# A change to a kernel

A Trainium2 kernel in raw Bass. Each change is traced through the code before it is run; then its result is given, and at the end why.

## The inputs

From the reference program:

~~~python
D_MODEL = 1024
BATCH = 1
SEQ = 256
DEPTH = 2
N_MEM = 256
RMS_EPS = 1e-6
N_SUBNORMS = 6
ML_HEADS = 4
ML_QK_DIM = D_MODEL // 2 // ML_HEADS
ML_V_DIM = D_MODEL // ML_HEADS
ML_CHUNK = 64
ML_GATE_CAP = 15.0
ML_IN_WIDTH = 2 * ML_HEADS * ML_QK_DIM + 2 * D_MODEL + 2 * ML_HEADS
SB_HEADS = 16
SB_HEAD_DIM = D_MODEL // SB_HEADS
SB_BLOCK = 128
XA_HEADS = 4
XA_HEAD_DIM = D_MODEL // XA_HEADS
D_FF = -(-8 * D_MODEL // (3 * 256)) * 256
N_ML_LAYERS = (DEPTH + 1) // 2
N_SB_LAYERS = DEPTH // 2
DEPTH_2 = 1
CHUNK = 64
Q_BLOCK = 128
EPS = 1e-6
HG_HEADS = 4
HG_DK = 128
HG_DV = 128
HG_WIDTH = HG_HEADS * HG_DK
FOX_HEADS = 8
FOX_DH = 64
FOX_WIDTH = FOX_HEADS * FOX_DH
MEM_HEADS = 4
MEM_DH = 128
MEM_WIDTH = MEM_HEADS * MEM_DH
N_BRANCH = 3
D_FF_2 = 2816
CONV_W = 3
IN_SPLITS = (HG_WIDTH, HG_WIDTH, HG_WIDTH, HG_WIDTH,
             FOX_WIDTH, FOX_WIDTH, FOX_WIDTH, FOX_HEADS,
             MEM_WIDTH, N_BRANCH * D_MODEL)
_drawn_inputs = setup_inputs
def setup_inputs(seed=0):
    out = dict(first_inputs(seed))
    for name, value in second_inputs(seed + 1).items():
        if name != "x":
            out[name + "_2"] = value
    return out
def setup_inputs(seed=0):
    import zlib
    import numpy as np
    out = dict(_drawn_inputs(seed))
    spreads = {}
    factors = {'ml_head_gain': 2.983,
     'mem_2': 2.677,
     'norm_mix_g_2': 8.0,
     'norm_mem_g_2': 8.0,
     'hgrn_lb_logits_2': 8.0,
     'hgrn_norm_g_2': 8.0,
     'fox_f_bias_2': 8.0,
     'fox_q_norm_g_2': 8.0,
     'fox_k_norm_g_2': 8.0,
     'mem_q_norm_g_2': 8.0,
     'mem_k_norm_g_2': 8.0,
     'norm_ffn_g_2': 8.0,
     'ffn_conv_b_2': 27.442}
    for name, (base, spread) in spreads.items():
        noise = np.random.default_rng([zlib.crc32(name.encode()), seed]).standard_normal(out[name].shape)
        drawn = base * np.exp(spread * noise) if base else spread * noise
        out[name] = __import__('jax').numpy.asarray(drawn.astype(out[name].dtype))
    for name, factor in factors.items():
        out[name] = (out[name] * factor).astype(out[name].dtype)
    return out
~~~

## The kernel

This version passes the check below. Parts that the changes do not touch are left out, as marked.

~~~python
from contextlib import ExitStack
import concourse.bass as bass
from concourse import mybir
ALU = mybir.AluOpType
ACT = mybir.ActivationFunctionType
AX = mybir.AxisListType
F32 = mybir.dt.float32
BF16 = mybir.dt.bfloat16
F32R = mybir.dt.float32r
U8 = mybir.dt.uint8
EPS = 1e-6
BIG = -1.0e30
D = 1024
NT = 2
FF = 2816
FT = FF // 128
NJ = FT // 2
NRAW = 3
NSP = 4
NAMES = """
K_act K_dve V_act V_dve act_step constants dve_step f_act f_cols f_conv f_first f_gate f_hi f_lo f_prod
f_tap2 f_up fb_in fx_e fx_m fx_p fx_pa fx_pd fx_s fx_t fx_v g1_in g2_in g3_in gains gains_T gate gb_in h_A
h_A01m h_cp h_d h_e h_f h_m1 h_m2 h_n h_o h_q h_r h_sq h_z half_sq heads_T heads_a heads_d heads_n hg_act
# ... lines 24 to 30 stand in the diff
SHARED = {
        "constants": (("mhalf", 1), ("ident", 1), ("identb", 1), ("sel", 2), ("masks", 3), ("ones", 2), ("levels", 1), ("v_ones",
        1), ("am0", 1)),
        "ml_act": (("mlq1", 1), ("ml_ig", 1), ("ml_fg", 1), ("ml_lf", 1), ("mlk1", 1), ("ml_em", 1), ("lb_exp", 1)),
        "ml_dve": (("mlq0", 1), ("ml_u", 2), ("mlk0", 1), ("ml_a", 1), ("ml_d", 1), ("ml_ng", 1), ("ml_acol", 1),
        ("lb_e", 1)),
        "m2_act": (("mk_act", 1), ("mv_act", 1), ("h_ln", 1), ("hi_act", 1), ("fq_act", 1), ("fk_act", 1), ("h_A01",
        1), ("f_ln", 1), ("fv_act", 2), ("mq_act", 1)),
        "m2_dve": (("mk_dve", 1), ("mv_dve", 1), ("h_k", 1), ("h_G", 1), ("hi_dve", 1), ("fq_dve", 1), ("fk_dve", 1),
        ("f_u", 1), ("f_min", 1), ("f_c", 1), ("f_ng", 1), ("f_gq", 1), ("f_cc", 1), ("mq_dve", 1)),
        "heads_T": (("ya_T", 4), ("fqT_T", 4), ("fkT_T", 4), ("mkT_T", 4), ("mqT_T", 4)),
        "heads_a": (("fqT_a", 2), ("fkT_a", 2), ("mkT_a", 2), ("mqT_a", 2)),
        "heads_d": (("fqT_d", 2), ("fkT_d", 2), ("mkT_d", 2), ("mqT_d", 2)),
        "heads_n": (("fq_n", 2), ("fk_n", 2), ("mq_n", 2), ("mk_n", 2)),
}
class Piece:
    def __init__(self, n, of, raw, hi, lo):
        self.n, self.of, self.raw, self.hi, self.lo = n, of, raw, hi, lo
class Narrow(Piece):
    def __init__(self, n, of, raw, both, hi, lo):
        super().__init__(n, of, raw, hi, lo)
        self.both = both
class Chunk:
    def __init__(self, n, src, view, pieces, tm_no, cut):
        self.n, self.src, self.view, self.pieces, self.tm_no, self.cut = n, src, view, pieces, tm_no, cut
        self.end = pieces[-1].n + 1
class Rows:
    def __init__(self, h, l, sem, need):
        self.h, self.l, self.sem, self.need, self.met = h, l, sem, need, 0
class Tiles:
    def __init__(self, tiles):
        self.tiles = tiles
    def __getitem__(self, i):
        return self.tiles[i[1]][:, i[2]]
def build_program(nc, I, out):
    ctx = ExitStack()
    with ctx:
        def sb(name, shape, dt=F32):
            return ctx.enter_context(nc.sbuf_tensor(name, shape, dt))
        ps = ctx.enter_context(nc.psum_tensor("ps", [128, 8, 512], F32))
        raw = sb("raw", [128, NRAW, 2048])
        whi = sb("whi", [128, NSP, 1024], F32R)
        wlo = sb("wlo", [128, NSP, 1024], F32R)
        xr = sb("xr", [128, NT, D])
        xn = sb("xn", [128, NT, D])
        RR = sb("RR", [128, 11264], F32R)
        Kx = sb("Kx", [128, 8, 256])
        Vx = sb("Vx", [128, NT, D])
        grow = sb("grow", [128, 4, D])
        ident = sb("ident", [128, 128])
        identb = sb("identb", [128, 128], BF16)
        mInc = sb("mInc", [128, 128], BF16)
        mStr = sb("mStr", [128, 128], BF16)
        mRow = sb("mRow", [128, 128], BF16)
        selr = sb("selr", [128, 8], F32R)
        lvl = sb("lvl", [128, 8, 128], U8)
# ... lines 87 to 128 left out
        def chunk(name, src, cut):
# ... lines 130 to 139 left out
            if cols == 8:
                p = len(pieces)
                both = whi[:, p % NSP, :].rearrange("p (k c) -> p k c", c=128)
                if cut == "g":
                    parts = [both[:, :, b:b + 64].rearrange("p k (g c) -> p k g c", g=2)[:, :, :, 0:4] for b in (0, 64)]
                    v = view.rearrange("p k (g c) -> p k g c", g=2)
                else:
                    parts, v = [both[:, :, b:b + 8] for b in (0, 32)], view
                mine.append(Narrow(p, n, v, both, *parts))
                pieces.append(mine[-1])
                views = []
            for v in views:
                p, k, c = len(pieces), v.shape[1], v.shape[2]
                mine.append(Piece(p, n, v, whi[:, p % NSP, 0:k * c].rearrange("p (k c) -> p k c", c=c),
                                  wlo[:, p % NSP, 0:k * c].rearrange("p (k c) -> p k c", c=c)))
# ... lines 155 to 205 left out
        for name, c in (("sbq2", 512), ("sbk2", 1536), ("sbq3", 768), ("sbk3", 1792)):
# ... lines 207 to 232 left out
        def end(name):
            return C[name].end
        S = {}
        for name in NAMES.split():
            S[name] = ctx.enter_context(nc.semaphore(name))
        before = {}
# ... lines 239 to 243 left out
        def at(name, n):
            return S[name], before.get(name, 0) + n
# ... lines 246 to 270 left out
        qT = reg(0, 2048).rearrange("p (k t) -> p k t", k=8)
        kT = reg(2048, 2048).rearrange("p (k t) -> p k t", k=8)
# ... lines 273 to 311 left out
        def tensor_program(pe):
# ... lines 313 to 384 left out
            def gate_rows(name, X, bank):
# ... lines 386 to 388 left out
                for k in range(8):
                    pe.matmul(o, p.both[:, k, :], X.h[:, k, :], start=k == 0, stop=False)
                    t = pe.matmul(o, p.both[:, k, :], X.l[:, k, :], start=False, stop=k == 7)
# ... lines 392 to 544 left out
            pe.wait_ge(*at("identb", 1))
            pe.wait_ge(*at("sel", 2))
            pe.wait_ge(*at("masks", 3))
            pe.wait_ge(*at("ml_ng", 1))
            for h in (1, 2, 3, 0):
# ... lines 550 to 554 left out
                pe.matmul(ps[:, b, 0:128], identb[:, :], mInc[:, :], start=True, stop=False, skip_group_check=True)
                pe.matmul(ps[:, b, 256:384], identb[:, :], mInc[:, :], start=False, stop=False, skip_group_check=True)
                sel = selr[:, h:h + 1].to_broadcast([128, 128])
                pe.matmul(ps[:, b, 0:256], sel, lg, start=False, stop=False, skip_group_check=True)
                pe.matmul(ps[:, b, 256:384], sel, lg[:, 128:256], start=False, stop=True,
                          skip_group_check=True).then_inc(S["ml_log"], 1)
# ... lines 561 to 580 left out
            tm("mlo1a", X, 0, 8, (3, 0), ("mlv_dve", 2))
            tm("mlo1b", X, 4, 8, (3, 0))
            M = Rows(memTh, memTl, S["m_lo"], [k + 1 for k in range(8)])
            pe.wait_ge(S["m_lo"], 8)
            pe.wait_ge(*at("v_ones", 1))
            for h in range(4):
                pe.matmul(ps[:, 4 + h, 0:257], DP[:, h, 0:128], V4[:, 0, h, 0:257], start=True, stop=True).then_inc(S["ml_num"], 1)
            pe.wait_ge(S["ml_og"], 2)
            keys(0, 0, 1, M)
            pe.wait_ge(S["ml_hs"], 1)
            for h in range(4):
                pe.matmul(ps[:, 4 + h, 0:257], DP[:, h, 128:256], V4[:, 0, h, 0:257], start=True, stop=False)
                pe.matmul(ps[:, 4 + h, 0:257], DP[:, h, 256:384], V4[:, 1, h, 0:257], start=False, stop=True).then_inc(S["ml_num"], 1)
            keys(0, 1, 2, M)
            pe.wait_ge(S["ml_og"], 4)
            keys(0, 2, 3, M)
            pe.wait_ge(S["ml_hs"], 2)
            values(0, 0, "a", M)
            pe.wait_ge(S["K_dve"], 2)
            pe.wait_ge(S["K_act"], 1)
            turn(xn, 8, "ml_z", (1, 2), (0, 1, 2, 3), "z_T")
            values(0, 0, "b", M)
            O = Rows(XTh, XTl, S["z_lo"], [k + 1 for k in range(8)])
            pe.wait_ge(S["z_lo"], 3)
            out_chunk("mlw", 0, O, ("z_lo", 7))
            out_chunk("mlw", 1, O, ("z_lo", 8))
            out_chunk("mlw", 2, O)
            out_chunk("mlw", 3, O)
            keys(0, 3, 5, M)
            pe.wait_ge(S["V_dve"], 1)
            pe.wait_ge(S["V_act"], 1)
            values(0, 1, "a", M)
            X = norm_rows(1)
            values(0, 1, "b", M)
            cross_attention(0, X, {})
            pe.wait_ge(S["xe"], 4)
            keys(1, 0, 4, M)
            keys(1, 1, 5, M)
            X = norm_rows(2)
            keys(1, 2, 6, M)
            pe.wait_ge(S["K_dve"], 3)
            pe.wait_ge(S["K_act"], 3)
            feed_forward(0, X)
            values(1, 0, "a", M)
            tm_tile("V1_0b", M, 4, 8, 6, 0)
            X = norm_rows(3)
            tm_tile("V1_0b", M, 4, 8, 7, 1)
            sb_O = Rows(Tiles([Hr[i // 2][:, i % 2, :] for i in range(6)] + [XTh[:, 6, :], XTh[:, 7, :]]),
                        Tiles([Hr[i // 2][:, 2 + i % 2, :] for i in range(6)] + [XTl[:, 6, :], XTl[:, 7, :]]),
                        S["sb_lo"], [k // 2 + 1 for k in range(8)])
            def sb_scores(p):
                if p >= 2:
                    pe.wait_ge(S["sb_c"], p - 1)
                if p % 2 == 0:
                    pe.wait_ge(S["sb_q"], p // 2 + 1)
# ... lines 636 to 645 stand in the diff
                    m.then_inc(S["sb_z"], 1)
            def sb_turn(p):
                pe.wait_ge(S["sb_a"], p + 1)
                for h in range(2):
                    for j in range(3):
                        c = slice(128 * j, 128 * j + 128)
                        m = pe.transpose(ps[:, 4 + 2 * (p % 2) + h, c], Sp[p % 3][:, h, c], ident[:, :])
                m.then_inc(S["sb_t"], 1)
            def sb_values(p):
                c = 256 * (p % 2)
                pe.wait_ge(S["sb_c"], p + 1)
                if p % 4 == 0:
                    pe.wait_ge(S["sbv_dve"], p // 4 + 1)
                    pe.wait_ge(S["sbv_act"], p // 4 + 1)
                if p in (2, 4):
                    pe.wait_ge(S["sb_lo"], p // 2)
                for h in range(2):
                    o = ps[64 * h:64 * h + 64, 3 if p < 6 else 4, :]
                    d = 128 * p + 64 * h
                    pe.matmul(o[:, c:c + 256], Vs[:, 0, d:d + 64], Aw[p % 2][:, h, 0:256], start=True, stop=False,
                              skip_group_check=True)
                    m = pe.matmul(o[:, c + 128:c + 256], Vs[:, 1, d:d + 64], Aw[p % 2][:, h, 256:384], start=False,
                                  stop=True, skip_group_check=True)
                m.then_inc(S["sb_v"], 1)
            pe.wait_ge(X.sem, X.need[2])
            fm("sbq0", X, 0)
            fm("sbk0", X, 1)
            fm("sbq1", X, 2)
            pe.wait_ge(S["V_dve"], 3)
            pe.wait_ge(S["V_act"], 3)
            sb_scores(0)
            fm("sbk1", X, 0)
            tm_tile("sbv0a", X, 0, 8, 1, 0)
            sb_scores(1)
            pe.wait_ge(S["sb_q"], 2)
            tm_tile("sbv0a", X, 0, 8, 2, 1)
            sb_turn(0)
            tm_tile("sbv0b", X, 4, 8, 1, 0)
            tm_tile("sbv0b", X, 4, 8, 2, 1)
            sb_scores(2)
            fm_piece("sbq2", X, 0, 0)
            sb_turn(1)
            sb_values(0)
            fm_piece("sbq2", X, 0, 1)
            sb_values(1)
            fm_piece("sbk2", X, 1, 0)
            sb_scores(3)
            fm_piece("sbk2", X, 1, 1)
            sb_turn(2)
            fm_piece("sbq3", X, 2, 0)
            sb_values(2)
            fm_piece("sbq3", X, 2, 1)
            sb_scores(4)
            pe.wait_ge(S["sb_q"], 3)
            fm_piece("sbk3", X, 0, 0)
# ... lines 701 to 705 left out
            pe.wait_ge(S["sb_q"], 4)
# ... lines 707 to 711 left out
            pe.wait_ge(S["sbv_dve"], 2)
# ... lines 713 to 724 left out
            pe.wait_ge(S["sb_lo"], 3)
# ... lines 726 to 844 left out
            def fox_pair(g, j):
                n = 2 * g + j
                both = [(ps[:, 4 + 2 * j + i, :], slice(64 * i, 64 * i + 64)) for i in range(2)]
                for i, (o, r) in enumerate(both):
                    sel = selr[:, 2 * n + i:2 * n + i + 1].to_broadcast([128, 128])
                    pe.matmul(o[:, 0:128], identb[:, :], mRow[:, :], start=True, stop=False, skip_group_check=True)
                    pe.matmul(o[:, 256:384], identb[:, :], mRow[:, :], start=False, stop=False, skip_group_check=True)
                    pe.matmul(o[:, 0:128], sel, lg[:, 0:128], start=False, stop=False, skip_group_check=True)
                    pe.matmul(o[:, 128:384], sel, lg, start=False, stop=False, skip_group_check=True)
                for o, r in both:
                    m = pe.matmul(o[:, 0:128], fqT[r, n, 0:128], fkT[r, n, 0:128], start=False, stop=False, skip_group_check=True)
                m.then_inc(S["fx_s"], 1)
                for o, r in both:
                    m = pe.matmul(o[:, 128:384], fqT[r, n, 128:256], fkT[r, n, :], start=False, stop=True, skip_group_check=True)
# ... lines 859 to 865 left out
            def fox_values(g):
                pe.wait_ge(S["fx_pa"], 2 * g + 2)
                pe.wait_ge(S["fx_pd"], 2 * g + 2)
                for h4 in range(4):
                    h, c = 4 * g + h4, 256 * (h4 // 2)
                    o = ps[64 * (h % 2):64 * (h % 2) + 64, 4, :]
                    pe.matmul(o[:, c:c + 256], fv[:, 0, 64 * h:64 * h + 64], PTf[:, h4, 0:256], start=True, stop=False,
                              skip_group_check=True)
                    m = pe.matmul(o[:, c + 128:c + 256], fv[:, 1, 64 * h:64 * h + 64], PTf[:, h4, 256:384], start=False,
                                  stop=True, skip_group_check=True)
# ... lines 876 to 986 left out
        def scalar_program(act):
            made = [0]
            own = [0]
            def hi_to(n):
                while made[0] < min(n, len(pieces)):
# ... lines 992 to 996 left out
                    if p.n >= NSP:
                        act.wait_ge(S["w_used"], p.n - NSP + 1)
                    act.activation(p.hi, p.raw, ACT.Copy).then_inc(S["w_hi"], 1)
                    made[0] += 1
            def past(name):
                hi_to(end(name) + NSP)
# ... lines 1003 to 1121 left out
            hi_to(end("mlk0") - 1 + NSP)
# ... lines 1123 to 1161 left out
                    if t or h:
                        act.wait_ge(S["h_sq"], 4 * t + h)
                    act.activation(sq[:, 0:256], heads(xn[:, t, :], 4)[:, h, :], ACT.Square,
                                   accum_out=h_st[t][0][:, h:h + 1]).then_inc(S["h_sq"], 1)
                if not t:
                    past("K0_0")
            past("K0_1")
            act.wait_ge(S["w_used"], end("K0_1"))
            act.activation(Kx[:, 2:4, :], two(ps[:, 2, :]), ACT.Copy).then_inc(S["K_act"], 1)
            past("K0_2")
            past("V0_0a")
            g = gain2(8)
            for k in range(8):
                b, half = half_bank(k, (0, 1, 2, 3))
                act.wait_ge(S["z_T"], k + (1 if half else 3))
                if half:
                    act.wait_ge(S["z_lo"], k - 1)
                act.activation(XTh[:, k, :], ps[:, b, 256 * half:256 * half + 256], ACT.Copy,
                               scale=g[:, k:k + 1]).then_inc(S["z_hi"], 1)
            past("V0_0b")
            evac(Vx[:, 1, 0:512], "V0_0b", 7, "V_act")
            past("mlw2")
            post_squares(0, ("tm_first", C["mlw3"].tm_no), ("w_used", end("mlw3")))
            past("mlw3")
            squares(1)
            past("K0_3")
            act.wait_ge(S["w_used"], end("K0_3"))
            act.activation(Kx[:, 6:8, :], two(ps[:, 5, :]), ACT.Copy).then_inc(S["K_act"], 1)
            past("V0_1a")
            norm_hi(1, gain1(0, 2))
            past("V0_1b")
            evac(Vx[:, 1, 512:1024], "V0_1b", 7, "V_act")
            cross_attention(0, {})
            post_squares(1, ("tm_first", C["xo0_3"].tm_no), ("w_used", end("xo0_3")))
            past("xo0_3")
            squares(2)
            past("K1_0")
            past("K1_1")
            act.wait_ge(S["w_used"], end("K1_1"))
            act.activation(Kx[:, 2:4, :], two(ps[:, 5, :]), ACT.Copy).then_inc(S["K_act"], 1)
            norm_hi(2, gain1(0, 4))
            past("K1_2")
            feed_forward(0)
            post_squares(2, ("f_first", 1), ("w_used", end(f"d0_{NJ - 1}")))
            past(f"d0_{NJ - 1}")
            act.preload_act_table_set("natural_log_exp_and_others")
            squares(3)
            past("V1_0a")
            norm_hi(3, gain1(1, 0))
            evac(Vx[:, 1, 0:512], "V1_0b", 7, "V_act")
            past("V1_0b")
            def sb_q(c):
                past(f"sbq{c}")
                act.wait_ge(S["w_used"], end(f"sbq{c}"))
                act.activation(qT[:, 2 * c:2 * c + 2, :], two(ps[:, (0, 2, 0, 2)[c], :]), ACT.Copy,
# ... lines 1217 to 1223 stand in the diff
            def sb_exps(p):
                act.wait_ge(S["sb_w"], p + 1)
                act.activation(Sp[p % 3], Sp[p % 3], ACT.Exp).then_inc(S["sb_a"], 1)
            def sb_out(n):
                act.wait_ge(S["sb_v"], 2 * n + 2)
                act.activation(Oh2[n], two(ps[:, 3 if n < 3 else 4, :]), ACT.Copy).then_inc(S["sb_hi"], 1)
            sb_q(0)
            past("sbk0")
            sb_q(1)
            sb_logs(0)
            past("sbk1")
            sb_exps(0)
            sb_logs(1)
            past("sbv0a")
            sb_exps(1)
            past("sbv0b")
            evac(Vs[:, 1, 0:512], "sbv0b", 2, "sbv_act")
            sb_logs(2)
            hi_to(end("sbq2") - 1 + NSP)
            sb_exps(2)
            sb_q(2)
            sb_out(0)
            hi_to(end("sbk2") - 1 + NSP)
            sb_logs(3)
            past("sbk2")
            hi_to(end("sbq3") - 1 + NSP)
            sb_exps(3)
            sb_logs(4)
            sb_q(3)
            past("sbk3")
            sb_exps(4)
            sb_out(1)
            sb_logs(5)
            past("sbv1a")
            sb_exps(5)
            past("sbv1b")
            evac(Vs[:, 1, 512:1024], "sbv1b", 2, "sbv_act")
            sb_logs(6)
            hi_to(end("K1_3") - 1 + NSP)
            sb_exps(6)
            past("K1_3")
            act.wait_ge(S["w_used"], end("K1_3"))
            act.activation(Kx[:, 6:8, :], two(ps[:, 1, :]), ACT.Copy).then_inc(S["K_act"], 1)
            sb_out(2)
            sb_logs(7)
            past("sbo0")
            sb_exps(7)
            past("sbo1")
            hi_to(end("sbo2") - 1 + NSP)
            sb_out(3)
            past("sbo2")
            post_squares(3, ("tm_first", C["sbo3"].tm_no), ("w_used", end("sbo3")))
            past("sbo3")
            squares(4)
            past("V1_1a")
# ... lines 1279 to 1469 left out
        def vector_program(dve):
            made = [0]
            own = [0]
            def lo_to(n):
                while made[0] < min(n, len(pieces)):
                    p = pieces[made[0]]
                    if p.n == 2:
                        dve.wait_ge(S["lo_first"], 1)
                    if p.n != 1:
                        dve.wait_ge(S["w_hi"], p.n + 1)
                        dve.tensor_tensor(p.lo, p.raw, p.hi.bitcast(F32), ALU.subtract).then_inc(S["w_lo"], 2 if p.n == 2 else 1)
                    made[0] += 1
            def past(name):
                lo_to(end(name) + NSP)
# ... lines 1484 to 1512 left out
            def post_add(i):
                for t in range(NT):
# ... lines 1515 to 1520 left out
                    dve.scalar_tensor_tensor(xr[:, t, :], xn[:, t, :], pa_st[i][t][2], xr[:, t, :], ALU.mult,
                                             ALU.add).then_inc(S["resid"], 1)
# ... lines 1523 to 1528 left out
            def soft(l, h, scale):
# ... lines 1530 to 1536 left out
                dve.tensor_tensor(P, P, ri.unsqueeze(2).to_broadcast([128, 2, 256]), ALU.mult).then_inc(S["xp"], 1)
# ... lines 1538 to 1556 left out
            def feed_forward(f):
                for j in range(NJ):
                    e = NJ * f + j + 1
                    bg, bu = up_banks(f, j)
                    if f == 2 and j == 0:
                        lo_to(end(f"g{f}_{j}") - 1 + NSP)
                    dve.wait_ge(S["w_used"], end(f"g{f}_{j}"))
                    dve.tensor_reduce(two(f_sum[j % 2]), ps[:, bg:bg + 2, :].rearrange("p b (a t) -> p b t a", a=2), AX.X, ALU.add).then_inc(S["f_gate"], 1)
                    past(f"g{f}_{j}")
                    if f == 2:
                        a4, tmp = two(f_sum[j % 2]), two(f_tmp[j % 2])
                        dve.wait_ge(S["f_tap2"], j + 1)
                        for i in range(2):
                            k = 2 * j + i
                            dve.wait_ge(S["dve_step"], step(dve.scalar_tensor_tensor(
                                tmp[:, i, 1:256], a4[:, i, 0:255], taps(1, k), tmp[:, i, 1:256], ALU.mult, ALU.add)))
                            c = dve.scalar_tensor_tensor(tmp[:, i, 2:256], a4[:, i, 0:254], taps(0, k), tmp[:, i, 2:256],
                                                         ALU.mult, ALU.add)
                        c.then_inc(S["f_conv"], 1)
                    dve.wait_ge(S["w_used"], end(f"u{f}_{j}"))
                    dve.tensor_reduce(two(f_prod[j % 2]), ps[:, bu:bu + 2, :].rearrange("p b (a t) -> p b t a", a=2), AX.X, ALU.add).then_inc(S["f_up"], 1)
# ... lines 1578 to 1590 left out
            lo_to(2)
            norm_lo(0, gain1(0, 0))
            lo_to(4)
# ... lines 1594 to 1599 left out
            for g, dst in ((32, fg), (0, ig)):
                dve.wait_ge(S["dve_step"], step(dve.tensor_scalar(dst, ps[g:g + 4, 2, 0:256], gb[g:g + 4, 0:1], None, ALU.add)))
                dve.tensor_tensor(dst, ps[64 + g:68 + g, 2, 0:256], dst, ALU.add).then_inc(S["ml_u"], 1)
# ... lines 1603 to 1606 left out
            dve.wait_ge(S["dve_step"], step(dve.tensor_tensor_scan(spc, onesf[0:4, :], fg, 0.0, ALU.mult, ALU.add)))
            dve.scalar_tensor_tensor(av, ig, 15.0, spc, ALU.mult, ALU.add).then_inc(S["ml_a"], 1)
# ... lines 1609 to 1641 left out
            dve.wait_ge(S["dve_step"], step(dve.tensor_tensor(lb_sum, lb_e[:, 0:4], lb_e[:, 4:8], ALU.add)))
            dve.wait_ge(S["dve_step"], step(dve.reciprocal(lb_sum, lb_sum)))
            dve.wait_ge(S["dve_step"], step(dve.tensor_tensor(lb, lb_e[:, 0:4], lb_sum, ALU.mult)))
            bounds = step(dve.tensor_scalar(oml, lb, -1.0, 1.0, ALU.mult, ALU.add))
            past("mlo0b")
            past("mlo1b")
            for t in range(NT):
                dn, rd, dm = den_st[t]
                hs = heads(xn[:, t, :], 4)
                dve.wait_ge(S["ml_num"], 4 * t + 4)
                dve.wait_ge(S["dve_step"], step(dve.tensor_copy(dn, ps[:, 4:8, 256:257].rearrange("p h o -> p (h o)"))))
                dve.wait_ge(*at("ml_em", 1))
                dve.wait_ge(S["dve_step"], step(dve.scalar_tensor_tensor(dm, dn, -1.0, emc[:, 8 * t + 4:8 * t + 8],
                                                                         ALU.mult, ALU.max)))
                dve.wait_ge(S["dve_step"], step(dve.tensor_tensor(dn, dn, dm, ALU.max)))
                dve.wait_ge(S["dve_step"], step(dve.reciprocal(rd, dn)))
                dve.tensor_tensor(hs, ps[:, 4:8, 0:256], rd.unsqueeze(2).to_broadcast([128, 4, 256]),
                                  ALU.mult).then_inc(S["ml_hs"], 1)
                dve.wait_ge(S["h_r"], t + 1)
                dve.wait_ge(S["ml_og"], 4)
                for h in range(4):
                    z = dve.scalar_tensor_tensor(hs[:, h, :], hs[:, h, :], h_st[t][2][:, h:h + 1],
                                                 og[:, t, 256 * h:256 * h + 256], ALU.mult, ALU.mult)
                z.then_inc(S["ml_z"], 1)
                if not t:
                    past("K0_0")
                    dve.wait_ge(*at("levels", 1))
                    pair(Kx[:, 0:2, :], "K0_0", 1, "K_dve")
            past("K0_2")
            pair(Kx[:, 4:6, :], "K0_2", 3, "K_dve")
            past("V0_0a")
            g = gain2(8)
            for k in range(8):
                b, half = half_bank(k, (0, 1, 2, 3))
                rest(XTh[:, k, :], XTl[:, k, :], b, half, g[:, k:k + 1], "z_hi", k + 1, "z_lo")
            past("V0_0b")
            first_tile(Vx[:, 0, 0:512], "V0_0b", 6, "V_dve")
            past("mlw2")
            post_add(0)
            past("mlw3")
            normed(1)
            past("K0_3")
            past("V0_1a")
            norm_lo(1, gain1(0, 2))
            past("V0_1b")
            first_tile(Vx[:, 0, 512:1024], "V0_1b", 6, "V_dve")
            cross_attention(0, {})
            post_add(1)
            past("xo0_3")
            normed(2)
            past("K1_0")
            pair(Kx[:, 0:2, :], "K1_0", 4, "K_dve")
            past("K1_1")
            norm_lo(2, gain1(0, 4))
            past("K1_2")
            pair(Kx[:, 4:6, :], "K1_2", 6, "K_dve")
            feed_forward(0)
            post_add(2)
            past(f"d0_{NJ - 1}")
            normed(3)
            past("V1_0a")
            first_tile(Vx[:, 0, 0:512], "V1_0b", 6, "V_dve")
            norm_lo(3, gain1(1, 0))
            past("V1_0b")
# ... lines 1706 to 1711 stand in the diff
                dve.wait_ge(S["dve_step"], step(dve.scalar_tensor_tensor(s, ps[:, b:b + 2, 0:384], 0.0, s, ALU.max, ALU.add)))
                for h in range(2):
                    z = step(dve.tensor_tensor_scan(s[:, h, ::-1], within, s[:, h, ::-1], 0.0, ALU.mult, ALU.add))
                dve.wait_ge(S["dve_step"], z)
                dve.tensor_tensor(s, ps[:, b:b + 2, 0:384], s, ALU.subtract).then_inc(S["sb_w"], 1)
            def sb_turned(p):
                b = 4 + 2 * (p % 2)
                dve.wait_ge(S["sb_t"], p + 1)
                dve.tensor_copy(Aw[p % 2], ps[:, b:b + 2, 0:384]).then_inc(S["sb_c"], 1)
            def sb_rest(n):
                dve.wait_ge(S["sb_hi"], n + 1)
                dve.tensor_tensor(Ol2[n], two(ps[:, 3 if n < 3 else 4, :]), Oh2[n].bitcast(F32), ALU.subtract).then_inc(S["sb_lo"], 1)
            past("sbq0")
# ... lines 1725 to 1759 stand in the diff
            sb_turned(7)
            past("sbo1")
            lo_to(end("sbo2") - 1 + NSP)
            sb_rest(3)
            past("sbo2")
            post_add(3)
            past("sbo3")
            normed(4)
            gain_columns(2)
            past("V1_1a")
            norm_lo(4, gain1(1, 2))
            first_tile(Vx[:, 0, 512:1024], "V1_1b", 6, "V_dve")
            mem_normed(1)
            past("V1_1b")
            cross_attention(1, {0: lambda: mem_lo(1, 0, gain2(24)), 1: lambda: mem_lo(1, 1, gain2(24))})
            post_add(4)
            past("xo1_3")
            normed(5)
            past("mka")
            first_tile(mk[:, 0, :], "mkb", 6, "mk_dve")
            norm_lo(5, gain1(1, 4))
            past("mkb")
            feed_forward(1)
            post_add(5)
            past(f"d1_{NJ - 1}")
            normed(6)
            past("mva")
            first_tile(mv[:, 0, :], "mvb", 6, "mv_dve")
            norm_lo(6, gain2(16))
            past("mvb")
            past("hf1")
            dve.wait_ge(S["dve_step"], bounds)
            for h in range(4):
                dve.wait_ge(S["h_f"], h // 2 + 1)
                f = dve.tensor_scalar(hf[:, h, :], hf[:, h, :], oml[:, h:h + 1], lb[:, h:h + 1], ALU.mult, ALU.add)
            dve.wait_ge(S["dve_step"], step(f))
            dve.tensor_scalar(hk, hf, -1.0, 1.0, ALU.mult, ALU.add).then_inc(S["h_k"], 1)
            dve.wait_ge(*at("h_ln", 1))
            for h in range(4):
                for t in range(NT):
                    G = dve.tensor_tensor_scan(hG[:, h, 128 * t:128 * t + 128], onesf[:, 0:128],
                                               hf[:, h, 128 * t:128 * t + 128], 0.0, ALU.mult, ALU.add)
            G.then_inc(S["h_G"], 1)
            kflat, gflat = reg(2048, 1024), reg(3072, 1024)
            def decayed(i):
                L = 1 << i
                kq, gr = KQ[i % 2], gflat.rearrange("p (b c) -> p b c", c=2 * L)
                dve.wait_ge(*at("h_G", 1))
                if i >= 2:
                    dve.wait_ge(S["h_A"], i)
                dve.tensor_tensor(kq.rearrange("p (b c) -> p b c", c=2 * L), gr,
                                  gr[:, :, L - 1:L].to_broadcast([128, 512 // L, 2 * L]), ALU.subtract).then_inc(S["h_d"], 1)
                dve.wait_ge(S["h_e"], 2 * i + 1)
                dve.tensor_tensor(early(kq, L), early(kq, L), early(kflat, L), ALU.mult).then_inc(S["h_m1"], 1)
            def kept(j, i):
                b = 4 + 2 * (j % 2)
                dve.wait_ge(S["h_A"], j + 1)
                if j == 0:
                    dve.wait_ge(*at("am0", 1))
                    dve.wait_ge(*at("levels", 1))
                    dve.copy_predicated(Am, lvl[:, 7, :].unsqueeze(1).to_broadcast([128, 8, 128]),
# ... lines 1821 to 1824 left out
                dve.copy_predicated(Am.rearrange("p g (b h l) -> p g b h l", h=2, l=1 << i)[:, :, :, 1, :],
                                    mask.unsqueeze(1).to_broadcast([128, 8, 64 >> i, 1 << i]),
                                    ps[:, b, :].rearrange("p (g b l) -> p g b l", g=8, l=1 << i)).then_inc(S["h_cp"], 1)
            def head_sums(n):
                src, nh = hn_src[n]
                for t in range(NT):
                    dve.wait_ge(S["hn_sq"], 2 * n + t + 1)
                    dve.tensor_reduce(hn_st[n][t][0], heads(sqa[n][:, 512 * t:512 * t + 512], nh), AX.X,
                                      ALU.add).then_inc(S["hn_ss"], 1)
            def head_scaled(n, done):
                src, nh = hn_src[n]
                for t in range(NT):
                    dve.wait_ge(S["hn_r"], 2 * n + t + 1)
                    x = heads(src[:, t, :], nh)
                    dve.tensor_tensor(x, x, hn_st[n][t][2].unsqueeze(2).to_broadcast([128, nh, 512 // nh]),
# ... lines 1840 to 1869 left out
            dve.tensor_tensor(kq7[:, :, 0, :], G4[:, :, 0, :], G4[:, :, 0, 127:128].to_broadcast([128, 4, 128]),
# ... lines 1871 to 1879 left out
            dve.wait_ge(S["dve_step"], step(dve.tensor_scalar(fl, ps[0:8, 0, 0:256], gb[0:8, 2:3], None, ALU.add)))
            dve.tensor_tensor(fl, ps[32:40, 0, 0:256], fl, ALU.add).then_inc(S["f_u"], 1)
# ... lines 1882 to 1885 left out
            dve.tensor_reduce(ho_st[0][0], heads(KQ[0][:, 0:512], 4), AX.X, ALU.add).then_inc(S["ho_ss"], 1)
            dve.wait_ge(*at("f_ln", 1))
            dve.wait_ge(S["dve_step"], step(dve.scalar_tensor_tensor(fl, fl, 0.0, fc, ALU.min, ALU.subtract)))
            dve.tensor_tensor_scan(fc, onesf[0:8, :], fl, 0.0, ALU.mult, ALU.add).then_inc(S["f_c"], 1)
            dve.wait_ge(S["ho_sq"], 2)
            dve.tensor_reduce(ho_st[1][0], heads(KQ[0][:, 512:1024], 4), AX.X, ALU.add).then_inc(S["ho_ss"], 1)
            for t in range(NT):
                o = KQ[0][:, 512 * t:512 * t + 512]
                dve.wait_ge(S["ho_r"], t + 1)
                dve.tensor_tensor(heads(o, 4), heads(ps[:, 6 + t, :], 4), ho_st[t][2].unsqueeze(2).to_broadcast([128, 4, 128]),
# ... lines 1896 to 1926 left out
            def fox_max(g):
# ... lines 1928 to 1930 left out
                for t in range(NT):
                    m, fcol = mx[:, 4 * t:4 * t + 4], fcc[:, 8 * t + 4 * g:8 * t + 4 * g + 4]
                    dve.wait_ge(S["dve_step"], step(dve.tensor_reduce(m, ps[:, 4:8, cols[t]], AX.X, ALU.max)))
                    dve.wait_ge(S["dve_step"], step(dve.tensor_tensor(m, m, fcol, ALU.add)))
                    dve.tensor_tensor(m, fcol, m, ALU.subtract).then_inc(S["fx_m"], 1)
            def fox_scaled(g):
# ... lines 1937 to 1939 left out
                for t in range(NT):
                    dve.tensor_tensor(Pf[:, :, cols[t]], Pf[:, :, cols[t]],
                                      ri[:, 4 * t:4 * t + 4].unsqueeze(2).to_broadcast([128, 4, 128 * (t + 1)]),
# ... lines 1943 to 2007 left out
            def half_add(t, half):
                c, name = slice(512 * half, 512 * half + 512), ("mo2", "mo3")[half]
                dve.wait_ge(*((S["w_used"], end(name)) if t else (S["tm_first"], C[name].tm_no)))
                dve.tensor_tensor(xr[:, t, c], xr[:, t, c], ps[:, 2 * t + half, :], ALU.add).then_inc(S["mo_add"], 1)
# ... lines 2012 to 2019 left out
            half_add(0, 1)
            normed(7, (0,))
            half_add(1, 0)
            tile_lo(0, gain2(32), range(4))
            half_add(1, 1)
            tile_lo(0, gain2(32), range(4, 8))
            normed(7, (1,))
            lo_to(end("mo2") - 1 + NSP)
            tile_lo(1, gain2(32), range(8))
            past("mo3")
            feed_forward(2)
            for t in range(NT):
                for half in range(2):
                    c = slice(512 * half, 512 * half + 512)
                    dve.wait_ge(S["f_first"], 3 + 2 * t + half)
                    dve.tensor_tensor(xr[:, t, c], xr[:, t, c], ps[:, 2 * t + half, :], ALU.add).then_inc(S["resid"], 1)
        def gpsimd_program(pool):
            own = [0]
            def step(i):
                own[0] += 1
                i.then_inc(S["pool_step"], 1)
                return own[0]
            def rstd(stat3, n, cnt, sem, need, done):
                ss, m, r = stat3
                pool.wait_ge(*at(sem, need))
                pool.wait_ge(S["pool_step"], step(pool.tensor_scalar(m, ss, 1.0 / cnt, EPS, ALU.mult, ALU.add)))
                pool.tensor_tensor(r, m, mhalf[:, 0:n], ALU.pow).then_inc(S[done], 1)
            def norm(no):
                for t in range(NT):
                    rstd(n_st[no][t], 1, D, "n_sq", 2 * no + t + 1, "n_r")
            def mem_norm(i):
                for t in range(NT):
                    rstd(m_st[i][t], 1, D, "m_sq", 2 * i + t + 1, "m_r")
            def post_norm(i):
                for t in range(NT):
                    rstd(pa_st[i][t], 1, D, "pa_sq", 2 * i + t + 1, "pa_r")
            def load_row(i):
                pool.dma_start(grow[:, i % 4, :],
                               I["norm_gains"][i // 3, 2 * (i % 3) + 1, :].partition_broadcast(128)).then_inc(S[f"row_in{i}"], 16)
            def head_norm(n):
                nh = hn_src[n][1]
                for t in range(NT):
                    rstd(hn_st[n][t], nh, 512 // nh, "hn_ss", 2 * n + t + 1, "hn_r")
            pool.memset(ident[:, :], 0.0)
            z = step(pool.memset(identb[:, :], 0.0))
            pool.memset(mhalf[:, :], -0.5).then_inc(S["mhalf"], 1)
            pool.wait_ge(S["pool_step"], z)
            pool.affine_select(ident[:, :], ident[:, :], [[-1, 128]], ALU.not_equal, 1.0, base=0,
                               channel_multiplier=1).then_inc(S["ident"], 1)
            pool.wait_ge(*at("mhalf", 1))
            norm(0)
            second = pieces[1]
            pool.wait_ge(S["w_hi"], 2)
            pool.tensor_tensor(second.lo, second.raw, second.hi.bitcast(F32), ALU.subtract).then_inc(S["lo_first"], 1)
            pool.affine_select(identb[:, :], identb[:, :], [[-1, 128]], ALU.not_equal, 1.0, base=0,
# ... lines 2075 to 2081 stand in the diff
            z = step(pool.memset(within, 1.0))
            pool.memset(onesf[:, :], 1.0).then_inc(S["ones"], 1)
            pool.wait_ge(S["pool_step"], z)
            pool.memset(within.rearrange("p (a c) -> p a c", c=128)[:, ::2, 0:1], 0.0).then_inc(S["ones"], 1)
            lf = Kx[:, 0:4, :].rearrange("p a (i t) -> p (a i) t", t=128)
            z = step(pool.memset(lf, 0.0))
            pool.wait_ge(S["pool_step"], z)
            for i in range(7):
                L = 1 << i
                v = late(lf[:, i, :], L)
                pool.wait_ge(S["pool_step"], step(pool.memset(v, 1.0)))
                pool.wait_ge(S["pool_step"], step(pool.affine_select(
                    v, v, [[-2 * L, 64 // L], [0, L]], ALU.is_ge, 0.0, base=0, channel_multiplier=1)))
                step(pool.affine_select(v, v, [[2 * L, 64 // L], [0, L]], ALU.is_ge, 0.0, base=L - 1, channel_multiplier=-1))
            z = step(pool.affine_select(lf[:, 7, :], lf[:, 7, :], [[-1, 128]], ALU.not_equal, 1.0, base=0, channel_multiplier=1))
            pool.wait_ge(S["pool_step"], z)
            pool.tensor_copy(lvl[:, :, :], lf).then_inc(S["levels"], 1)
            row = 0
            for nm in ("mem_norm_gain", "ml_head_gain", "norm_mix_g_2", "norm_mem_g_2", "norm_ffn_g_2"):
                v = I[nm] if nm == "mem_norm_gain" else I[nm].rearrange("o d -> (o d)")
                pool.dma_start(grows[row:row + 8, 1, :], v.rearrange("(k p) -> k p", p=128)).then_inc(S["g2_in"], 16)
                row += 8
            pool.dma_start(grows[40:48, 1, :], I["hgrn_lb_logits_2"].rearrange("l (k p) -> (l k) p", p=128)).then_inc(S["g2_in"], 16)
            pool.dma_start(grows[48:49, 1, :], I["hgrn_norm_g_2"]).then_inc(S["g2_in"], 16)
            pool.dma_start(grows[49:50, 1, :], I["mem_q_norm_g_2"]).then_inc(S["g2_in"], 16)
            pool.dma_start(grows[50:51, 1, :], I["mem_k_norm_g_2"]).then_inc(S["g2_in"], 16)
            for i, nm in enumerate(("fox_q_norm_g_2", "fox_k_norm_g_2")):
                for h in range(2):
                    pool.dma_start(grows[51 + i:52 + i, 1, 64 * h:64 * h + 64], I[nm]).then_inc(S["g2_in"], 16)
            pool.dma_start(grows[0:66, 2, :], I["ffn_conv_w_2"].rearrange("o j (k p) -> (o j k) p", p=128)).then_inc(S["g3_in"], 16)
            pool.dma_start(grows[66:88, 2, :], I["ffn_conv_b_2"].rearrange("o (k p) -> (o k) p", p=128)).then_inc(S["g3_in"], 16)
            pool.dma_start(gb[0:8, 2:3], I["fox_f_bias_2"].rearrange("o p -> p o")).then_inc(S["fb_in"], 16)
            for i in range(4):
                load_row(i)
            mem_norm(0)
            pool.memset(V4[:, :, :, 256:257], 1.0).then_inc(S["v_ones"], 1)
            for t in range(NT):
                rstd(h_st[t], 4, 256, "h_sq", 4 * t + 4, "h_r")
            post_norm(0)
            pool.wait_ge(S["pa_m"], 2)
            load_row(4)
            norm(1)
            post_norm(1)
            pool.wait_ge(S["pa_m"], 4)
            load_row(5)
            norm(2)
            post_norm(2)
            norm(3)
            post_norm(3)
            pool.wait_ge(S["m_x"], 2)
            for t in range(NT):
                pool.dma_start(mem_tm[:, t, :], m2[:, t, :]).then_inc(S[f"mem1_in{t}"], 16)
            norm(4)
            mem_norm(1)
            post_norm(4)
# ... lines 2137 to 2156 left out
            for n, half in enumerate((0, 0, 1, 1)):
                for t in range(NT):
# ... lines 2159 to 2163 left out
                    pool.tensor_tensor(dst, dst, bt[:, 512 * t:512 * t + 512], ALU.add).then_inc(S["mg"], 1)
            for t in range(NT):
                ss, m, r = n_st[7][t]
                pool.wait_ge(S["half_sq"], 2 * t + 2)
                pool.wait_ge(S["pool_step"], step(pool.tensor_scalar(m, half_sq[t][0], half_sq[t][1], EPS, ALU.add, ALU.add)))
# ... lines 2169 to 2225 left out
~~~

## The check

Each version is built for the chip and then run in the instruction-level simulator with its race detector on. The run must end, and the outputs must be finite and agree with the reference within bounds. A version can fail by a data race, a semaphore race, a deadlock, NaN or inf, wrong values, a read of memory that it has not written, or a refusal by the build. The simulator fills memory that was never written with NaN and refuses most reads of bytes that still belong to an earlier tile. The race detector takes semaphore waits and drains, with what follows from them, as order. Queue order serves between TensorE's matmuls and transposes, except in the row-tile case below; on another engine it does not order a compute instruction's write after an earlier compute instruction's read, whatever the distance. It also counts as data races, when nothing orders them, two engines on one PSUM bank and 32-partition quadrant, reads included; two matmuls from different row tiles of one tiling mode into one bank and quadrant; and two Pool instructions in which different Q7 cores both read or both write the same 16 partitions, the cores being counted from each operand's start partition. A wait on an engine's compute instruction covers its earlier compute instructions. Most reads of SBUF or PSUM bytes last written under another tensor's name are refused, padding included.

## Change 1, to the kernel above

~~~diff
--- before.py
+++ after.py
@@ -24,7 +24,7 @@
 hn_r hn_sq hn_ss ho_r ho_sq ho_ss lg_zero lo_first m2_act m2_dve mT_T mT_hi mT_lo m_T m_hi m_lo m_r m_sq m_x
 mem0_in0 mem0_in1 mem1_in0 mem1_in1 mg mg0 ml_act ml_cols ml_dec ml_dve ml_hs ml_log ml_num ml_og ml_p ml_qk
 ml_z mlv_act mlv_dve mo_add mt n_T n_hi n_lo n_r n_sq n_x out pa_m pa_r pa_sq pool_step resid row_in0 row_in1
-row_in2 row_in3 row_in4 row_in5 sb_a sb_c sb_hi sb_k sb_ln sb_lo sb_q sb_t sb_v sb_w sb_z sbv_act sbv_dve
+row_in2 row_in3 row_in4 row_in5 sb_a sb_c sb_hi sb_k sb_ln sb_lo sb_m sb_q sb_t sb_v sb_w sb_z sbv_act sbv_dve
 tm_first w_first w_hi w_lo w_raw0 w_raw1 w_raw2 w_used x_in0 x_in1 xe xm xo xo_hi xp xq xs xt xv xw ya_hi
 ya_lo yb_hi yb_lo z_T z_hi z_lo
 """
@@ -636,10 +636,7 @@
                     pe.wait_ge(S["sb_k"], p // 2 + 1)
                 both = [(ps[:, 4 + 2 * (p % 2) + h, :], slice(64 * h, 64 * h + 64)) for h in range(2)]
                 for o, r in both:
-                    pe.matmul(o[:, 0:128], mStr[:, :], identb[:, :], start=True, stop=False, skip_group_check=True)
-                    pe.matmul(o[:, 256:384], mStr[:, :], identb[:, :], start=False, stop=False, skip_group_check=True)
-                for o, r in both:
-                    m = pe.matmul(o[:, 128:384], qT[r, p, 128:256], kT[r, p, :], start=False, stop=False, skip_group_check=True)
+                    m = pe.matmul(o[:, 128:384], qT[r, p, 128:256], kT[r, p, :], start=True, stop=False, skip_group_check=True)
                 m.then_inc(S["sb_z"], 1)
                 for o, r in both:
                     m = pe.matmul(o[:, 0:128], qT[r, p, 0:128], kT[r, p, 0:128], start=False, stop=True, skip_group_check=True)
@@ -1217,7 +1214,7 @@
                                scale=0.125).then_inc(S["sb_q"], 1)
             def sb_logs(p):
                 b, s = 4 + 2 * (p % 2), Sp[p % 3]
-                act.wait_ge(S["sb_z"], 3 * p + 3)
+                act.wait_ge(S["sb_m"], p + 1)
                 act.wait_ge(S["act_step"], step(act.activation(s, ps[:, b:b + 2, 0:384], ACT.Abs)))
                 act.wait_ge(S["act_step"], step(act.activation(s, s, ACT.Exp, scale=-1.0)))
                 act.activation(s, s, ACT.Ln, bias=1.0).then_inc(S["sb_ln"], 1)
@@ -1706,6 +1703,12 @@
             def sb_k(c):
                 past(f"sbk{c}")
                 pair(kT[:, 2 * c:2 * c + 2, :], f"sbk{c}", (1, 0, 1, 0)[c], "sb_k")
+            def sb_mask(p):
+                b = 4 + 2 * (p % 2)
+                diagonal = ps[:, b:b + 2, :].rearrange("p b (x c) -> p b x c", c=128)[:, :, 0:3:2, :]
+                dve.wait_ge(S["sb_z"], 3 * p + 3)
+                dve.tensor_tensor(diagonal, diagonal, mStr[:, :].unsqueeze(1).unsqueeze(1).to_broadcast([128, 2, 2, 128]),
+                                  ALU.add).then_inc(S["sb_m"], 1)
             def sb_sums(p):
                 b, s = 4 + 2 * (p % 2), Sp[p % 3]
                 dve.wait_ge(S["sb_ln"], p + 1)
@@ -1725,35 +1728,44 @@
             sb_k(0)
             past("sbq1")
             dve.wait_ge(*at("ones", 2))
+            dve.wait_ge(*at("masks", 3))
+            sb_mask(0)
             sb_sums(0)
             sb_k(1)
+            sb_mask(1)
             sb_sums(1)
             sb_turned(0)
             past("sbv0a")
             first_tile(Vs[:, 0, 0:512], "sbv0b", 1, "sbv_dve")
             past("sbv0b")
+            sb_mask(2)
             sb_turned(1)
             sb_sums(2)
             past("sbq2")
             sb_rest(0)
             lo_to(end("sbk2") - 1 + NSP)
+            sb_mask(3)
             sb_turned(2)
             sb_sums(3)
             sb_k(2)
             past("sbq3")
+            sb_mask(4)
             sb_turned(3)
             sb_sums(4)
             sb_k(3)
             sb_rest(1)
+            sb_mask(5)
             sb_turned(4)
             sb_sums(5)
             first_tile(Vs[:, 0, 512:1024], "sbv1b", 1, "sbv_dve")
             past("sbv1a")
             past("sbv1b")
+            sb_mask(6)
             sb_turned(5)
             sb_sums(6)
             past("K1_3")
             sb_rest(2)
+            sb_mask(7)
             sb_turned(6)
             sb_sums(7)
             past("sbo0")
@@ -2075,7 +2087,7 @@
                                channel_multiplier=1).then_inc(S["identb"], 1)
             pool.memset(lg.bitcast(F32), 0.0).then_inc(S["sel"], 1)
             pool.tensor_tensor(selr[:, :], ident[:, 0:8], ident[:, 32:40], ALU.add).then_inc(S["sel"], 1)
-            for m, cm, st_, base in ((mInc, -1, 1, 0), (mStr, -1, 1, -1), (mRow, 1, -1, 0)):
+            for m, cm, st_, base in ((mInc, -1, 1, 0), (mStr, 1, -1, -1), (mRow, 1, -1, 0)):
                 pool.wait_ge(S["pool_step"], step(pool.memset(m[:, :], 0.0)))
                 pool.affine_select(m[:, :], m[:, :], [[st_, 128]], ALU.is_ge, BIG, base=base,
                                    channel_multiplier=cm).then_inc(S["masks"], 1)
~~~

### Trace

**Step 1. The hunks.**
1. NAMES gains semaphore `sb_m`.
2. `sb_scores` loses two mask matmuls per head. The matmul into columns 128:384 now has `start=True` (banks 4+2*(p%2)+h).
3. `sb_logs` waits on `sb_m` p+1 instead of `sb_z` 3p+3.
4. New `sb_mask(p)` on Vector: waits `sb_z` 3p+3, adds `mStr` to columns 0:128 and 256:384 of banks b and b+1, increments `sb_m`.
5. The Vector sequence gains a wait on `masks` 3 and eight `sb_mask` calls.
6. `mStr` is built with the signs of column step and channel multiplier exchanged.

**Step 2. Mask orientation.** The old select kept 0 where `-p + j - 1 >= 0`. `matmul(o, mStr, identb)` gave its transpose, so out[q,k] was 0 for k < q and BIG otherwise. The new select keeps 0 where `p - j - 1 >= 0`, that is j < p. Used untransposed it gives out[q,k] = 0 for k < q. The two masks agree element by element, in the same bf16 value of -1e30.

**Step 3. PSUM flags.** Does losing the first `start=True` expose old sums? For p=0 the matmul on 128:384 of bank 4 clears the bits of the bank over the quadrants it writes and overwrites. The next, on 0:128 with `start=False`, finds clear bits and overwrites. The Trainium skill's PSUM page states exactly this: `first_mm` clears the whole 2 KiB bank on the written quadrants, and a later write without it overwrites where the bit is clear. Heads 0 and 1 use row tiles 0 and 64, but banks 4 and 5, so no bank is shared.

**Step 4. Count of `sb_z`.** One increment follows the first loop. The increment after the second matmul, `m.then_inc(S["sb_z"], 1)`, sits at loop depth and runs twice. That is three per p: 3 for p=0, 15 for p=4, 24 for p=7, matching 3p+3.

**Step 5. Operands of `sb_mask`.** `diagonal` is [128,2,2,128], with x = 0 and 2 from `0:3:2`, columns 0:128 and 256:384. The broadcast `mStr` has the same shape. There is one PSUM input and one SBUF input, and the output is fp32. Three free dimensions fit the 3-D patterns of `tensor_tensor`. `mStr` is written on Pool before `masks` reaches 3, and Vector waits `at("masks", 3)` before `sb_mask(0)`.

**Step 6. Data order around the new write.** Could `sb_mask(2)` overwrite banks 4 and 5 while `sb_turned(0)` reads them? It waits `sb_z` 9, from `sb_scores(2)`, which waited `sb_c` 1, set by that copy. `sb_logs(p)` reads after `sb_m` p+1. `sb_sums(p)` reads after `sb_ln` p+1, which itself follows `sb_m`. At the end, `sb_mask(7)` touches banks 6 and 7, while transposes of p=6 and values of p=6 use 4, 5. The order holds for both parities.

**Step 7. Progress, first trips.** `sb_logs(p)` on Scalar now depends on Vector having reached `sb_mask(p)`, so everything Vector waits on before that call must not lie behind `sb_logs(p)` on Scalar.
- p=0: Vector passes `sbq1` first, needing `w_hi` up to end(sbq1)+4. Scalar runs `past("sbq1")` within `sb_q(1)` before `sb_logs(0)`.
- p=1: Vector's `sb_k(1)` needs `past("sbk1")`. Scalar makes it before `sb_exps(0)` and `sb_logs(1)`; `sb_exps(0)` needs `sb_w` 1, from `sb_sums(0)`, which is earlier on Vector.
- p=2: Vector passes `sbv0b`. Scalar has `past("sbv0b")` before `sb_logs(2)`. TensorE reaches `sb_scores(2)` with `sb_c` 1 and `sb_a` 1 available.
- p=3: Vector runs `past("sbq2")`, `sb_rest(0)`, then `lo_to(end("sbk2") - 1 + NSP)`. Scalar has `sb_q(2)`, `sb_out(0)` and the same count with `hi_to` before `sb_logs(3)`. It matches exactly.

**Step 8. Progress at p=4.** Vector's order is `sb_sums(3)`, `sb_k(2)`, `past("sbq3")`, `sb_mask(4)`. Scalar's order is `sb_logs(3)`, `past("sbk2")`, `hi_to(end("sbq3") - 1 + NSP)`, `sb_exps(3)`, `sb_logs(4)`, `sb_q(3)`.

Let E = end("sbq3"), NSP = 4. Vector's `past("sbq3")` is `lo_to(E + 4)`. Its last piece is n = E+3, and `dve.wait_ge(S["w_hi"], p.n + 1)` asks for E+4. Scalar's `hi_to(E - 1 + 4)` makes pieces up to n = E+2, leaving `w_hi` at E+3. Piece E+3 is made only by `past("sbq3")` inside `sb_q(3)`, after `sb_logs(4)`.

Had an earlier Scalar call already made it? The highest before is `past("sbk2")`, end(sbk2)+4. `fm_piece` takes pieces 0 and 1 of `sbq3`, so that equals E+2. Neither `sb_exps` nor `sb_logs` makes pieces. Had Vector already passed piece E+3? Its previous reach, by `sb_k(2)`, is also E+2. The cap `len(pieces)` is no help, because `sbk3`, `sbv1a` and many others follow.

So Vector waits for `w_hi` = E+4; Scalar in `sb_logs(4)` waits for `sb_m` = 5; `sb_m` 5 comes only from `sb_mask(4)`, behind Vector's wait. Nothing on TensorE or Pool increments either semaphore. The omitted lines of `hi_to` stand inside its loop and cannot raise the loop's bound.

**Step 9. Was the old cycle open?** The old `sb_logs(4)` needed `sb_z` 15, from `sb_scores(4)`. That needs `sb_c` 3 and `sb_k` 3, both given by Vector before `past("sbq3")`. Scalar could therefore go on to `sb_q(3)` and make piece E+3. The new `sb_m` wait alone closes the cycle.

**Step 10. Remaining calls.** `sb_mask(5)` to `sb_mask(7)` follow the stall. `sb_mask(5)` stands after `sb_k(3)` and `sb_rest(1)`, whose Scalar parts `past("sbk3")` and `sb_out(1)` precede `sb_logs(5)`. `sb_mask(6)` follows `past("sbv1b")`, also made before `sb_logs(6)`. `sb_mask(7)` follows `past("K1_3")` and `sb_rest(2)`, matched before `sb_logs(7)`. Only p=4 is out of step.

**Step 11. Weighing.** Mask values, flags, operand rules and data order all hold. The wait cycle at p=4 depends on fixed program orders and counts, so it should occur on every schedule. The forecast is a deadlock between Scalar in `sb_logs(4)` and Vector in `past("sbq3")`.

Verdict before the run: it deadlocks (chance of passing: 3 in 100).

### Result

The version deadlocked.

~~~text
DeadlockException: Deadlock detected!
simulate(): machine quiescent with 61 timeline(s) still parked — deadlock:
  core 0 I-1234: parked on SemWait { wait: SyncWait { sync_type: semaphore, id: 217, ant_name: Some("sb_m"), wait_mode: sem_ge_imm, wait_value: Some(5), wait_reg: None }, receive_overhead_ns: 8 }
  core 0 I-223: parked on SemWait { wait: SyncWait { sync_type: semaphore, id: 228, ant_name: Some("w_lo"), wait_mode: sem_ge_imm, wait_value: Some(163), wait_reg: None }, receive_overhead_ns: 0 }
  core 0 I-3220: parked on SemWait { wait: SyncWait { sync_type: semaphore, id: 227, ant_name: Some("w_hi"), wait_mode: sem_ge_imm, wait_value: Some(163), wait_reg: None }, receive_overhead_ns: 7 }
[cut]
~~~

## Trying a fix

Step 8 found this fault. The message shows I-1234 parked on sb_m 5 and I-3220 on w_hi 163, its E+4, so E is 159. I-223, on w_lo 163, likely waits behind them. The message is cut. sb_mask(4) has to precede past("sbq3").

~~~diff
--- before.py
+++ after.py
@@ -1749,6 +1749,6 @@
             sb_sums(3)
             sb_k(2)
+            sb_mask(4)
             past("sbq3")
-            sb_mask(4)
             sb_turned(3)
             sb_sums(4)
~~~

sb_mask(4) now needs only sb_z 15. The scores before it need sb_c 3, sb_k 3, sb_q 3 and pieces below 159, all supplied earlier. Scalar then passes sb_logs(4) and sb_q(3) makes the piece Vector awaits. The remaining risk is at p=5 to 7, where TensorE lines are left out: values needing a later sb_c ahead of sb_scores(p) would stall again. The printed pattern speaks against that. Chance of passing: 86 in 100.

The patched version passed the check.

The run confirms that the version ends with correct outputs and without a reported race, and that `sb_mask(5)` to `sb_mask(7)` need no move; it was not run on a chip. The patch cures the fault and keeps the whole change. Vector now waits for `sb_z` 15 before it makes the low parts of pieces 161 and 162. The forecast's doubt about p=5 to 7 rested on left-out TensorE lines.

## Why change 1 failed

The deciding rule is in the code: each engine meets its waits in program order, so a wait may not stand ahead of a step that its own supplier waits for before it supplies the awaited increment. Before the change, `sb_logs(4)` waited on `sb_z` 15, which TensorE supplies without Vector passing `past("sbq3")`. A chip would hang too: the Trainium skill's hang-debugging page lists unsatisfiable semaphore waits as a cause. Not run there.

The trace in hindsight. The forecast was right, and step 8 decided it. Step 9 names correctly what kept the old order open.

Step 8 rests partly on left-out lines: the chunk order, and two pieces for `sbq3`, inferred from the `fm_piece` calls. The printed values agree with both, though `end("sbq3")` itself cannot be counted from the printed lines. The patched version settles the doubts of steps 2, 3, 5 and 6 on mask values, flags, operands and order for the simulator, and step 10's claim that `sb_mask(5)` to `sb_mask(7)` are placed soundly.

To carry over. When work moves to another engine and a wait is redirected to it, check for every trip that no wait ahead of the new work needs something that the waiting engine supplies only after the redirected wait. Shared piece counters belong to this check: a lead of one piece, `past(name)` against `hi_to(end(name) - 1 + NSP)`, closes a cycle when the waiting engine makes that piece only after the redirected wait.
